# A change to a kernel

A Trainium2 kernel in raw Bass. Each change is traced through the code before it is run; then its result is given, and at the end why.

## The inputs

From the reference program:

~~~python
D_MODEL = 1024
BATCH = 1
SEQ = 128
DEPTH = 1
DEC_BATCH = 1
DEC_SEQ = 2048
PAST_LEN = 128
GRID_W = 64
D_MIX = D_MODEL
D_ATT = D_MIX // 2
D_CONV = D_MIX - D_ATT
HEAD_DIM = 64
V_DIM = 2 * HEAD_DIM
N_ATT_HEADS = D_ATT // V_DIM
CONV_W = 3
ROPE_FREQS = HEAD_DIM // 4
ROPE_BASE = 10000.0
Q_BLOCK = 128
EPS = 1e-6
SPLITS = (D_ATT, D_ATT, D_ATT, D_ATT, D_CONV, D_CONV, D_CONV, D_CONV)
D_IN = sum(SPLITS)
kernel_name = "hymba_diffattn_shortconv_dit_step"
_drawn_inputs = setup_inputs
def setup_inputs(seed: int = 0) -> dict:
    key = jax.random.key(seed)
    ks = jax.random.split(key, 20)
    f = jnp.float32
    nrm = lambda k, s, sc: jax.random.normal(k, s, f) * sc
    return {
        "x_prompt": nrm(ks[0], (BATCH, SEQ, D_MODEL), 1.0),
        "x_sample": nrm(ks[1], (DEC_BATCH, DEC_SEQ, D_MODEL), 1.0),
        "cache_k": nrm(ks[2], (DEC_BATCH, DEPTH, PAST_LEN, N_ATT_HEADS, 2, HEAD_DIM), 1.0),
        "cache_v": nrm(ks[3], (DEC_BATCH, DEPTH, PAST_LEN, N_ATT_HEADS, V_DIM), 1.0),
        "c": nrm(ks[4], (DEC_BATCH, D_MODEL), 1.0),
        "c_ctx": nrm(ks[5], (D_MODEL,), 1.0),
        "norm_w": 1.0 + nrm(ks[6], (DEPTH, D_MODEL), 0.02),
        "w_ada": nrm(ks[7], (DEPTH, D_MODEL, 3 * D_MODEL), 0.5 * D_MODEL ** -0.5),
        "b_ada": nrm(ks[8], (DEPTH, 3 * D_MODEL), 0.02),
        "w_in": nrm(ks[9], (DEPTH, D_MODEL, D_IN), D_MODEL ** -0.5),
        "q_norm_w": 1.0 + nrm(ks[10], (DEPTH, HEAD_DIM), 0.02),
        "k_norm_w": 1.0 + nrm(ks[11], (DEPTH, HEAD_DIM), 0.02),
        "lambda_q1": nrm(ks[12], (DEPTH, HEAD_DIM), 0.1),
        "lambda_k1": nrm(ks[13], (DEPTH, HEAD_DIM), 0.1),
        "lambda_q2": nrm(ks[14], (DEPTH, HEAD_DIM), 0.1),
        "lambda_k2": nrm(ks[15], (DEPTH, HEAD_DIM), 0.1),
        "subln_w": 1.0 + nrm(ks[16], (DEPTH, V_DIM), 0.02),
        "conv_w": nrm(ks[17], (DEPTH, CONV_W, D_CONV), CONV_W ** -0.5),
        "conv_b": nrm(ks[18], (DEPTH, D_CONV), 0.02),
        "w_out": nrm(ks[19], (DEPTH, D_MIX, D_MODEL), D_MIX ** -0.5),
    }
def setup_inputs(seed=0):
    import zlib
    import numpy as np
    out = dict(_drawn_inputs(seed))
    spreads = {}
    factors = {'cache_k': 8.0,
     'cache_v': 8.0,
     'norm_w': 2.843,
     'q_norm_w': 8.0,
     'k_norm_w': 2.739,
     'lambda_q1': 8.0,
     'lambda_k1': 4.597,
     'lambda_q2': 64.0,
     'lambda_k2': 8.0,
     'subln_w': 64.0,
     'conv_b': 26.682}
    for name, (base, spread) in spreads.items():
        noise = np.random.default_rng([zlib.crc32(name.encode()), seed]).standard_normal(out[name].shape)
        drawn = base * np.exp(spread * noise) if base else spread * noise
        out[name] = __import__('jax').numpy.asarray(drawn.astype(out[name].dtype))
    for name, factor in factors.items():
        out[name] = (out[name] * factor).astype(out[name].dtype)
    return out
~~~

## The kernel

This version passes the check below. Parts that the changes do not touch are left out, as marked.

~~~python
import math
from contextlib import ExitStack
import numpy as np
import concourse.bass as bass
from concourse import mybir
F32 = mybir.dt.float32
F32R = mybir.dt.float32r
ALU = mybir.AluOpType
ACT = mybir.ActivationFunctionType
AX = mybir.AxisListType
P = 128
D = 1024
DJ = D // P
SAMPLE, PROMPT, CACHE = 2048, 128, 128
T = SAMPLE + PROMPT
KEYS = SAMPLE + CACHE
KCOLS = KEYS + PROMPT
H = 4
HD = 64
N = 512
TG = T // N
GROUPS = [(g * N, N) for g in range(TG)] + [(SAMPLE, PROMPT)]
NG = len(GROUPS)
XG = 256
XGROUPS = [(g * XG, XG) for g in range(SAMPLE // XG)] + [(SAMPLE, PROMPT)]
KT = KEYS // P
TILES = T // P
EPS = 1e-6
LAM_INIT = 0.8 - 0.6 * math.exp(-0.3 * 0)
BANKS = 5
QK_UNITS = 2 * NG
CV = 5
CV_UNITS = CV * NG
QT = SAMPLE // P
ITS = H * QT // 4
TGROUPS = [(0, 4), (4, 4), (8, 4), (12, 4), (16, 1)]
PIECES = [(0, 1024), (1024, SAMPLE), (SAMPLE, KEYS)]
S_COMB, S_TR, S_PV, S_OUT = 2, 3, 5, 7
NT = H * QT
def wait(eng, sem, value):
    if isinstance(value, int) and value <= 0:
        return
    eng.wait_ge(sem, value)
def hymba_layer(nc, a):
    spill = {}
    for name, shape in (("k", [H, 2, P, KCOLS]), ("q", [H, 2, P, T]), ("v", [H, P, KT + 1, 2, P]),
                        ("ga", [H, P, T]), ("cv", [H, 2, P, T]), ("att", [H, P, T])):
        spill[name] = nc.dram_tensor(f"spill_{name}", shape, F32, kind="Internal").ap()
    ctx = ExitStack()
    with ctx:
        def sb(name, shape, dt=F32, c=ctx):
            return c.enter_context(nc.sbuf_tensor(name, shape, dt))
        def sem(name):
            return ctx.enter_context(nc.semaphore(name))
        ps = ctx.enter_context(nc.psum_tensor("ps", [P, 8, N], F32))
# ... lines 56 to 104 left out
            worw = sb("worw", [P, 2, DJ, P], F32, cctx)
# ... lines 106 to 126 left out
        gs, ccs, cc_, chi, clo = (scr[:, i * N:(i + 1) * N] for i in range(2, 7))
# ... lines 128 to 131 left out
        def useq(tg):
            c0, n = GROUPS[tg]
            return (up, 0, n) if tg == TG else (ub, c0, n)
# ... lines 135 to 142 left out
        stored = sem("stored")
        q_stored = [sem(f"q_stored{i}") for i in range(2)]
        aux_stored = sem("aux_stored")
# ... lines 146 to 159 left out
        w_lo = sem("w_lo")
        z_mm = sem("z_mm")
        z_used = sem("z_used")
# ... lines 163 to 172 left out
        cvc = sem("cvc")
        tapped = sem("tapped")
        s_p = sem("s_p")
        s_k = sem("s_k")
# ... lines 177 to 205 left out
        c_raw = [sem(f"c_raw{i}") for i in range(2)]
        c_whi = sem("c_whi")
        c_wlo = sem("c_wlo")
# ... lines 209 to 223 left out
        V_UNITS = TILES
        QK0 = V_UNITS
        CV0 = V_UNITS + H * QK_UNITS
        ALL = CV0 + H * CV_UNITS
        XN = len(XGROUPS)
        CHUNKS = 32
        QKC, CVC = 4, 12
        CV_SLOT = [4, 1, 2, 3, 0]
        CV_RAW = [0, 1, 0, 1, 0]
        def f32(ap):
            return ap.bitcast(F32)
        def r32(ap):
            return ap.bitcast(F32R)
        def v_tiles(g):
            return range(max(0, 2 * g - 3), 2 * g - 1) if g < XN else range(2 * g - 3, TILES)
        def trbank(g):
            cnt = TGROUPS[g][1]
            return ps[:, 5 + g % 2, 0:cnt * P] if g < 4 else ps[:, 4, 2 * P:(2 + cnt) * P]
        @block.sync
        def _(sp):
            def load_w(c, buf):
                sp.dma_start(raw[:, buf], a["w_in"][c]).then_inc(s_raw[buf], 16)
            sp.dma_start(cst[:], a["cst"]).then_inc(s_const, 16)
            sp.dma_start(small[:], a["small"]).then_inc(s_const, 16)
            sp.dma_start(lamv[:], a["lam"]).then_inc(s_const, 16)
            def load_ada(hf):
                wait(sp, mod_mm, hf - 1)
                sp.dma_start(wad[:, hf % 2], a["w_ada"][4 * hf:4 * hf + 4].rearrange("n p j c -> p n j c"))\
                    .then_inc(s_wada[hf % 2], 16)
# ... lines 253 to 259 left out
            for hl, src in ((0, vhi), (1, vlo)):
                sp.dma_start(spill["k"][:, hl, :, SAMPLE:KEYS].rearrange("h p t -> p h t"),
                             src.rearrange("p (h t) -> p h t", h=H)).then_inc(stored, 16)
            sp.dma_start(vraw, a["cache_v"]).then_inc(s_craw, 16)
            load_ada(2)
            sp.wait_ge(hi_ready, 2)
            sp.wait_ge(lo_ready, 2)
            for hl, src in ((0, vhi), (1, vlo)):
                sp.dma_start(spill["v"][:, :, KT - 1, hl, :].rearrange("h p e -> p h e"),
                             src.rearrange("p (h e) -> p h e", h=H)).then_inc(stored, 16)
            load_ada(3)
            sp.dma_start(xs[:, 1], a["xT"][:, :, XG:2 * XG]).then_inc(s_x[1], 16)
# ... lines 272 to 275 left out
            for c in range(2, 6):
                sp.wait_ge(w_lo, c - 1)
                load_w(c, c % 2)
            for g in range(1, XN + 1):
# ... lines 280 to 283 left out
                if g == 4:
                    sp.wait_ge(w_lo, 5)
                    load_w(6, 0)
                if g == XN:
                    sp.wait_ge(hlo_ready, XN)
                    sp.wait_ge(sum_mm, XN)
                    sp.dma_start(scr[:, 0:2 * T], a["rope"]).then_inc(s_rope, 16)
                for t in v_tiles(g):
                    sp.wait_ge(hi_ready, 2 + t + 1)
                    sp.wait_ge(z_used, t + 1)
                    for hl, src in ((0, vhi), (1, vlo)):
                        sp.dma_start(spill["v"][:, :, t if t < TILES - 1 else KT, hl, :].rearrange("h p e -> p h e"),
                                     src.rearrange("p (h e) -> p h e", h=H)).then_inc(stored, 16)
            sp.wait_ge(nv_ready, 1)
            sp.dma_start(a["new_v"], vraw).then_inc(aux_stored, 16)
            for h in range(H):
                for u in range(QK_UNITS):
                    c0, n = GROUPS[u % NG]
                    if u == 2:
                        sp.wait_ge(w_lo, 6 + 2 * h)
                        load_w(7 + 2 * h, 1)
                    if u == 7:
                        sp.wait_ge(w_lo, 7 + 2 * h)
                        load_w(8 + 2 * h, 0)
                    sp.wait_ge(q_hi, QK_UNITS * h + u + 1)
                    if u == NG - 1:
                        sp.dma_start(a["new_k"][h], qt1[u % 2][:, 0:n]).then_inc(aux_stored, 16)
                    sp.wait_ge(q_lo, QK_UNITS * h + u + 1)
                    dst = spill["k"] if u < NG else spill["q"]
                    col = c0 if u != NG - 1 else KEYS
                    for hl, src in ((0, qhi), (1, qlo)):
                        sp.dma_start(dst[h, hl, :, col:col + n], src[u % 2][:, 0:n]).then_inc(q_stored[u % 2], 16)
            for f in range(H):
                c = CVC + CV * f
                for tg in range(NG):
                    c0, n = GROUPS[tg]
                    if tg == 0:
                        sp.wait_ge(w_lo, c + 2)
                        load_w(c + 3, 1)
                        sp.wait_ge(w_lo, c + 3)
                        load_w(c + 4, 0)
                        if f + 1 < H:
                            sp.wait_ge(w_lo, c + 5)
                            load_w(c + 5, 0)
                            load_w(c + 6, 1)
                    sp.wait_ge(z_used, CV0 + CV_UNITS * f + CV * tg + 1)
                    sp.dma_start(spill["ga"][f, :, c0:c0 + n], gs[:, 0:n]).then_inc(aux_stored, 16)
                    for tc in ([] if tg == 0 else [tg - 1] if tg < TG else [TG - 1, TG]):
                        c0, n = GROUPS[tc]
                        sp.wait_ge(cvc, 4 + 6 * (NG * f + tc) + 6)
                        for hl, src in ((0, chi), (1, clo)):
                            sp.dma_start(spill["cv"][f, hl, :, c0:c0 + n], src[:, 0:n]).then_inc(stored, 16)
                if f + 1 < H:
                    sp.wait_ge(w_lo, c + 6)
                    load_w(c + 7, 0)
            sp.wait_ge(z_mm, ALL)
            sp.wait_ge(stored, 32 * (2 + V_UNITS))
            for i in range(2):
                sp.wait_ge(q_stored[i], 32 * H * QK_UNITS // 2)
            def load_q(t, head, col):
                for ver in range(2):
                    for hl in range(2):
                        half = HD * (hl ^ ver)
                        sp.dma_start(f32(qb[half:half + HD, t, ver]),
                                     spill["q"][head, hl, :, col:col + P].rearrange("(m d) t -> d m t", m=2))\
                            .then_inc(s_q[t], 16)
            def load_k(head):
                for hl in range(2):
                    sp.dma_start(f32(kb[HD * hl:HD * hl + HD, head % 2]),
                                 spill["k"][head, hl, :, 0:KEYS].rearrange("(m d) t -> d m t", m=2)).then_inc(s_k, 16)
            def load_v(head, part):
                j0, j1 = (0, 9) if part == 0 else (9, KT)
                sp.dma_start(f32(vb[:, j0:j1]), spill["v"][head, :, j0:j1]).then_inc(s_v[part], 16)
            def load_prompt():
                for head in range(H):
                    for hl in range(2):
                        for ver in range(2):
                            half = HD * (hl ^ ver)
                            sp.dma_start(f32(qp[half:half + HD, ver, 2 * head:2 * head + 2]),
                                         spill["q"][head, hl, :, SAMPLE:T].rearrange("(m d) t -> d m t", m=2))\
                                .then_inc(s_p, 16)
                        sp.dma_start(f32(kp[HD * hl:HD * hl + HD, 2 * head:2 * head + 2]),
                                     spill["k"][head, hl, :, KEYS:KCOLS].rearrange("(m d) t -> d m t", m=2))\
                            .then_inc(s_p, 16)
                sp.dma_start(f32(vp[:]), spill["v"][:, :, KT].rearrange("h p l e -> p h l e")).then_inc(s_p, 16)
            load_q(0, 0, 0)
            load_k(0)
            for t in range(1, 4):
                load_q(t, 0, t * P)
            load_v(0, 0)
            load_v(0, 1)
            sp.wait_ge(stored, 32 * (2 + V_UNITS + H * NG))
            sp.wait_ge(aux_stored, 16 * (1 + H + H * NG))
            load_prompt()
            for it in range(ITS):
                head = it // 4
                for t in range(4):
                    sp.wait_ge(s_pair, 4 * (4 * it + t + 1))
                    if it % 4 == 0 and t == 0 and head + 1 < H:
                        load_k(head + 1)
                    if it % 4 == 0 and head > 0 and t == 3:
                        sp.wait_ge(pv_mm, 4 * it - 1)
                        load_v(head, 0)
                    if it % 4 == 1 and head > 0 and t == 0:
                        sp.wait_ge(pv_mm, 4 * (it - 1))
                        load_v(head, 1)
                    if it + 1 < ITS:
                        load_q(t, (it + 1) // 4, ((it + 1) % 4) * 4 * P + t * P)
            def loads(tg):
                c0, n = GROUPS[tg]
                par = tg % 2
                wait(sp, c_lo, 4 * tg)
                if tg == 0:
                    sp.wait_ge(t_mm, 5 * NT)
                if tg < TG:
                    for i in range(2):
                        sp.wait_ge(att_stored[i], 16 * (ITS - 4 + tg + 1))
                else:
                    sp.wait_ge(aux_stored, 16 * (1 + H + H * NG + 1))
                sp.dma_start(atr[:, :, 0:n], spill["att"][:, :, c0:c0 + n].rearrange("h p t -> p h t")).then_inc(c_at, 16)
                sp.dma_start(gar[:, :, 0:n], spill["ga"][:, :, c0:c0 + n].rearrange("h p t -> p h t")).then_inc(c_at, 16)
                wait(sp, pv_mm, (NT - 2, NT, 0, 0, 0)[tg])
                wait(sp, o_mm, DJ * (tg - 1))
                for hl in range(2):
                    sp.dma_start(f32(mix[:, par, hl, H:DJ, 0:n]),
                                 spill["cv"][:, hl, :, c0:c0 + n].rearrange("f p t -> p f t")).then_inc(c_mix[par], 16)
                wait(sp, o_used, DJ * (tg - 1))
                if tg == 0:
                    sp.wait_ge(pv_mm, NT)
                    sp.wait_ge(aux_stored, 16 * (1 + H + H * NG + 1))
                    for i in range(2):
                        sp.wait_ge(att_stored[i], 16 * ITS)
                sp.dma_start(xr[:, par, :, 0:n], a["xT"][:, :, c0:c0 + n]).then_inc(c_x[par], 16)
            def load_wo(n):
                wait(sp, c_wlo, n - 1)
                sp.dma_start(worw[:, n % 2], a["w_out"][n]).then_inc(c_raw[n % 2], 16)
            for n in range(DJ):
                load_wo(n)
            loads(0)
            for tg in range(NG):
                if tg + 1 < NG:
                    loads(tg + 1)
                c0, n = GROUPS[tg]
                for o in range(DJ):
                    sp.wait_ge(o_used, DJ * tg + o + 1)
                    sp.dma_start(a["y"][o, :, c0:c0 + n], yo[:, o % 4, 0:n]).then_inc(o_st[o % 4], 16)
            for i in range(4):
                sp.wait_ge(o_st[i], 16 * 2 * NG)
        @block.gpsimd
        def _(pool):
            pool.memset(eps[:], EPS).then_inc(zr_ready, 1)
            pool.memset(lamc[:, 0:1], 1.0).then_inc(p_t1, 1)
            pool.wait_ge(s_rope, 16)
            def qk_unit(h, u, unit=True, lo=True):
                k = QK_UNITS * h + u
                b = u % 2
                if unit:
                    n = GROUPS[u % NG][1]
                    t1, t2 = qt1[b][:, 0:n], qt2[b][:, 0:n]
                    cols = slice(GROUPS[u % NG][0], GROUPS[u % NG][0] + n)
                    if u == NG + 1:
                        pool.wait_ge(aux_stored, 16 * (h + 2))
                    pool.wait_ge(z_used, QK0 + k + 1)
                    wait(pool, q_hi, k - 1)
                    wait(pool, q_lo, k - 1)
                    pool.tensor_tensor(t1, qzn[b][:, 0:n], cosT[:, cols], ALU.mult).then_inc(p_t1, 1)
                    pool.wait_ge(sh_ready, k + 1)
                    pool.tensor_tensor(t2, t2, sinT[:, cols], ALU.mult).then_inc(p_t2, 1)
                    pool.wait_ge(p_t1, 1 + k + 1)
                    pool.wait_ge(p_t2, k + 1)
                    pool.tensor_tensor(t1, t1, t2, ALU.add).then_inc(zr_ready, 1)
                if lo:
                    n = GROUPS[(u - 1) % NG][1]
                    pool.wait_ge(q_hi, k)
                    if u > 2 or not isinstance(h, int) or h > 0:
                        pool.wait_ge(q_stored[1 - b], 32 * (5 * h + (u - 3) // 2 + 1))
                    pool.tensor_tensor(r32(qlo[1 - b][:, 0:n]), qt1[1 - b][:, 0:n], qhi[1 - b][:, 0:n], ALU.subtract)\
                        .then_inc(q_lo, 1)
# ... lines 462 to 467 left out
            def bc(x):
                return x.rearrange("p (m o) -> p m o", o=1).to_broadcast([P, 2, 3])
            def three(x):
                return x.rearrange("p (m c) -> p m c", m=2)
# ... lines 472 to 489 left out
            def diffs(n, b):
                pool.wait_ge(gm_done, n + 1)
                pool.tensor_tensor(three(stt[:, b, 2, :]), bc(stt[:, b, 5, 2:4]), three(stt[:, b, 0, :]), ALU.subtract)\
                    .then_inc(d_done, 1)
# ... lines 494 to 501 left out
        def _(pe):
            def sums(k, n, lhsT, parts, bank):
                pe.wait_ge(sq_ready, k + 1)
                wait(pe, std_ready, k - 1)
                for j, part in enumerate(parts):
                    mm = pe.matmul(ps[:, bank, 0:n], lhsT, part, start=(j == 0), stop=(j == len(parts) - 1))
                mm.then_inc(sum_mm, 1)
            def passes(out, slot_of, rhs_of):
                todo = [(0, 0), (0, 1), (1, 0)]
                for i, (l, r) in enumerate((l, r) for _ in range(1) for l, r in todo):
                    for j in range(DJ):
                        mm = pe.matmul(out, slot_of(l, j), rhs_of(r, j),
                                       start=(i == 0 and j == 0), stop=(i == 2 and j == DJ - 1))
                mm.then_inc(z_mm, 1)
            pe.wait_ge(s_const, 48)
            def mod_turn(hf):
                pe.wait_ge(mod_cp, hf + 1)
                for i in range(4 * hf, 4 * hf + 4):
                    mm = pe.transpose(ps[:, 7, 2 * i:2 * i + 2], modr[0:2, i * P:(i + 1) * P], ident[0:2, 0:2])
                mm.then_inc(mod_tr, 1)
# ... lines 522 to 535 left out
            for g in range(XN):
                pe.wait_ge(hlo_ready, g + 1)
                if g == 0:
                    pe.wait_ge(w_lo, 4)
                for t in range(2 * g, min(2 * g + 2, TILES)):
                    wait(pe, z_used, t - 4)
                    passes(ps[:, t % BANKS, :], lambda l, j: hT[:, l, j, t * P:(t + 1) * P],
                           lambda r, j: w[:, 0:4, r, j, :])
# ... lines 544 to 546 left out
            def qk_sums(k, u):
                n = GROUPS[u % NG][1]
                sums(XN + k, n, blk, [qsq[u % 2][:, 0:n]], 5 + (XN + u) % 2)
            def qk_unit(h, u, last=True):
                c0, n = GROUPS[u % NG]
                k = QK_UNITS * h + u
                if u % NG == 0:
                    pe.wait_ge(w_lo, QKC + 2 * h + u // NG + 1)
                pe.wait_ge(z_used, QK0 + k - 4)
                passes(ps[:, (QK0 + u) % BANKS, 0:n], lambda l, j: w[:, 4 if u < NG else 0, l, j, :],
                       lambda r, j: hT[:, r, j, c0:c0 + n])
                if last:
                    qk_sums(k - 1, (u - 1) % QK_UNITS)
# ... lines 560 to 565 left out
            with pe.Fori(0, H) as f:
                for tg in range(NG):
                    c0, n = GROUPS[tg]
                    for s in range(CV):
                        if tg == 0:
                            pe.wait_ge(w_lo, CVC + CV * f + s + 1)
                        pe.wait_ge(z_used, CV0 + CV_UNITS * f + CV * tg + s - 4)
                        passes(ps[:, (CV0 + s) % BANKS, 0:n], lambda l, j: w[:, CV_SLOT[s], l, j, :],
                               lambda r, j: hT[:, r, j, c0:c0 + n])
            def prompt_scores():
                pe.wait_ge(s_p, 16 * (6 * H + 1))
                pe.wait_ge(exp_done, 4 * NT)
                for m in range(2 * H):
                    for ver in range(2):
                        mm = pe.matmul(ps[:, m // 4, (m % 4) * P:(m % 4 + 1) * P], qp[:, ver, m], kp[:, m],
                                       start=(ver == 0), stop=(ver == 1))
                mm.then_inc(pr_mm, 1)
            def prompt_transposes():
                pe.wait_ge(pr_v, 7)
                for h in range(H):
                    mm = pe.transpose(ps[:, 2, h * P:(h + 1) * P], ap_[:, h * P:(h + 1) * P], ident)
                mm.then_inc(pr_mm, 1)
            def prompt_product():
                pe.wait_ge(pr_v, 8)
                for h in range(H):
                    for i, (l, r) in enumerate(((0, 0), (0, 1), (1, 0))):
                        mm = pe.matmul(ps[:, 3, h * P:(h + 1) * P], vp[:, h, l], atp[:, r, h],
                                       start=(i == 0), stop=(i == 2))
                mm.then_inc(pr_mm, 1)
            def transposes(n, t, g):
                j0, cnt = TGROUPS[g]
                if g == 0:
                    pe.wait_ge(a_ready, 2 * (n + 1))
                    pe.wait_ge(a1_ready, n + 1)
                wait(pe, t_lo, 5 * n + g - 1 if g in (2, 3) else 5 * n if g == 4 else 5 * (n - 1) + g + 3)
                for i in range(cnt):
                    mm = pe.transpose(trbank(g)[:, i * P:(i + 1) * P], e0[:, t, (j0 + i) * P:(j0 + i + 1) * P], ident)
                mm.then_inc(t_mm, 1)
            def product(b, half, part):
                js = (range(0, 9), range(9, KT))[half]
                todo = [(j, l, r) for j in js for l, r in ((0, 0), (0, 1), (1, 0))]
                cut = [0] + [len(todo) * i // 3 for i in range(4)] if half == 0 else [len(todo) * i // 4 for i in range(5)]
                for i in range(cut[part], cut[part + 1]):
                    j, l, r = todo[i]
                    mm = pe.matmul(ps[:, 7, b * 2 * P:(b + 1) * 2 * P], vb[:, j, l], at[:, b, r, j, :],
                                   start=(half == 0 and i == 0), stop=(half == 1 and i == len(todo) - 1))
                if part == 3:
                    mm.then_inc(pv_mm, 1)
            def scores(it, t, out, m, k0, k1):
                for ver in range(2):
                    for c0 in range(k0, k1, N):
                        c1 = min(c0 + N, k1)
                        keys = kb[:, 0, m, c0:c1] if isinstance(it, int) else \
                            kb[:, bass.ds((it // 4) % 2, 1), m, c0:c1].rearrange("p o t -> p (o t)")
                        mm = pe.matmul(out[:, c0 - k0:c1 - k0], qb[:, t, ver, m], keys, start=(ver == 0), stop=(ver == 1))
                return mm
            def step(it, t, sc=True, tr=True, tr_last=True, pv=True):
                n = 4 * it + t
                for p in range(4):
                    if sc:
# ... lines 626 to 631 left out
                        scores(it, t, pair, p // 2, *PIECES[p % 2]).then_inc(s_pair, 1)
                    if p == 0 and tr_last:
                        if sc or n == NT:
                            pe.wait_ge(expc_done, n)
                        transposes(n - 1 - S_TR, (t - 1 - S_TR) % 4, 4)
                    if pv:
                        half = 1 - t % 2
                        b = 0 if t in (1, 2) else 1
                        if p == 1 - half:
                            pe.wait_ge(s_v[half], 16 * ((it + (2 if t == 0 else 3)) // 4))
                            if half == 0:
                                pe.wait_ge(t_lo, 5 * (n - 4) + 3)
                                wait(pe, att_evac, 2 * it - (2 if t == 1 else 1))
                            else:
                                pe.wait_ge(t_lo, 5 * (n - 4))
                        product(b, half, p)
                    if tr:
                        transposes(n - S_TR, (t - S_TR) % 4, p)
                    if sc and p == 1:
                        wait(pe, expc_done, n)
                        wait(pe, t_lo, 5 * (n - S_TR))
                        scores(it, t, ps[:, 4, 0:P], 0, SAMPLE, KEYS)
                        scores(it, t, ps[:, 4, P:2 * P], 1, SAMPLE, KEYS).then_inc(s_ctx, 1)
            for it in range(2):
                for t in range(4):
                    n = 4 * it + t
                    step(it, t, tr=n >= S_TR, tr_last=n > S_TR, pv=n >= S_PV)
            with pe.Fori(2, ITS) as it:
                for t in range(4):
                    step(it, t)
            prompt_scores()
            for n in range(NT, NT + S_PV):
                step(n // 4, n % 4, sc=False, tr=n < NT + S_TR, tr_last=n <= NT + S_TR)
                if n == NT + 1:
                    prompt_transposes()
                if n == NT + 2:
                    prompt_product()
            def csums(k, n):
                pe.wait_ge(c_sq, k + 1)
                wait(pe, c_std, k - 1)
                pe.matmul(ps[:, 6 + k % 2, 0:n], ones, csq[:, 0:n], start=True, stop=True).then_inc(c_sum, 1)
            for h in range(H):
                csums(h, GROUPS[0][1])
            for tg in range(NG):
                c0, n = GROUPS[tg]
                for o in range(DJ):
                    k = DJ * tg + o
                    if tg == 0:
                        pe.wait_ge(c_wlo, o + 1)
                    if o == 0:
                        pe.wait_ge(c_mix[tg % 2], 32 * (tg // 2 + 1))
                    wait(pe, o_used, k - 3)
                    for half, js in ((0, range(H, DJ)), (1, range(H))):
                        if o == 0 and half == 1:
                            pe.wait_ge(c_lo, H * (tg + 1))
                        for i, (l, r) in enumerate(((0, 0), (0, 1), (1, 0))):
                            for j in js:
                                mm = pe.matmul(ps[:, k % 4, 0:n], wo[:, o, l, j], mix[:, tg % 2, r, j, 0:n],
                                               start=(half == 0 and i == 0 and j == H),
                                               stop=(half == 1 and i == 2 and j == H - 1))
                    mm.then_inc(o_mm, 1)
# ... lines 693 to 695 left out
        def _(act):
# ... lines 697 to 701 left out
            act.activation(r32(vhi), vraw, ACT.Copy).then_inc(hi_ready, 1)
            def w_split(c, buf, slot, ordinal):
                act.wait_ge(s_raw[buf], 16 * (ordinal + 1))
                act.activation(w[:, slot, 0], raw[:, buf], ACT.Copy).then_inc(w_hi, 1)
            def v_hi(t):
                act.wait_ge(z_mm, t + 1)
                act.wait_ge(stored, 32 * (2 + t))
                act.activation(r32(vhi), ps[:, t % BANKS, :], ACT.Copy).then_inc(hi_ready, 1)
            def x_square(g):
                n = XGROUPS[g][1]
                act.wait_ge(s_x[g % 2], 16 * (g // 2 + 1))
                wait(act, sum_mm, g)
                if g == 0:
                    act.wait_ge(lo_ready, 2)
                act.activation(xsq[:, :, 0:n], xs[:, g % 2, :, 0:n], ACT.Square).then_inc(sq_ready, 1)
            def mod_copy(hf):
                act.wait_ge(mod_mm, hf + 1)
                act.activation(modr[0:2, hf * N:(hf + 1) * N], ps[0:2, hf % BANKS, :], ACT.Copy).then_inc(mod_cp, 1)
            act.wait_ge(s_craw, 32)
            act.wait_ge(stored, 32)
            act.activation(r32(vhi), vraw, ACT.Copy).then_inc(hi_ready, 1)
            mod_copy(0)
# ... lines 724 to 726 left out
            def x_root(g):
                n = XGROUPS[g][1]
                act.wait_ge(sum_mm, g + 1)
                wait(act, rstd_ready, g)
                act.activation(xstd[:, 0:n], ps[:, 5 + g % 2, 0:n], ACT.Sqrt, scale=1.0 / D, bias=eps[:])\
                    .then_inc(std_ready, 1)
# ... lines 733 to 760 left out
            for t in v_tiles(XN):
                v_hi(t)
            act.wait_ge(stored, 32 * (2 + V_UNITS))
            act.wait_ge(aux_stored, 16)
            def qk_unit(h, u, sq=True, root=True, hi=True):
                k = QK_UNITS * h + u
                b = u % 2
                if sq:
                    n = GROUPS[u % NG][1]
                    act.wait_ge(z_mm, QK0 + k + 1)
                    act.wait_ge(sum_mm, XN + k - 1)
                    act.activation(qsq[b][:, 0:n], ps[:, (QK0 + u) % BANKS, 0:n], ACT.Square).then_inc(sq_ready, 1)
                if root:
                    n = GROUPS[(u - 1) % NG][1]
                    act.wait_ge(sum_mm, XN + k)
                    act.wait_ge(z_used, QK0 + k - 2)
                    act.activation(qrs[1 - b][:, 0:n], ps[:, 5 + (XN + u - 1) % 2, 0:n], ACT.Sqrt,
                                   scale=1.0 / HD, bias=eps[:]).then_inc(std_ready, 1)
                if u == 1 and sq:
                    act.wait_ge(z_mm, QK0 + QK_UNITS * h)
                    w_split(QKC + 2 * h + 1, 1, 0, 2 + h)
                if u == 6:
                    act.wait_ge(z_mm, QK0 + QK_UNITS * h + NG)
                    w_split(QKC + 2 * h + 2, 0, 4, 3 + h)
                if hi:
                    n = GROUPS[(u - 2) % NG][1]
                    act.wait_ge(zr_ready, 1 + k - 1)
                    if u > 3 or not isinstance(h, int) or h > 0:
                        act.wait_ge(q_stored[b], 32 * (5 * h + (u - 4) // 2 + 1))
                    act.activation(r32(qhi[b][:, 0:n]), qt1[b][:, 0:n], ACT.Copy).then_inc(q_hi, 1)
            for u in range(QK_UNITS):
                qk_unit(0, u, root=u > 0, hi=u > 1)
            with act.Fori(1, H) as h:
                for u in range(QK_UNITS):
                    qk_unit(h, u)
            w_split(CVC + 1, 1, CV_SLOT[1], 6)
            qk_unit(H, 0, sq=False)
            qk_unit(H, 1, sq=False, root=False)
            act.wait_ge(q_lo, H * QK_UNITS)
            def conv(f, last):
                for s in range(1, CV):
                    if s == 1 and isinstance(f, int) and f == 0:
                        continue
                    act.wait_ge(z_mm, CV0 + CV_UNITS * f - 4 + s)
                    w_split(0, CV_RAW[s], CV_SLOT[s], {1: 6 + 2 * f, 2: 7 + 3 * f, 3: 7 + 2 * f, 4: 8 + 3 * f}[s])
                for tg in range(NG):
                    n = GROUPS[tg][1]
                    for s in range(2):
                        act.wait_ge(z_mm, CV0 + CV_UNITS * f + CV * tg + s + 1)
                        act.wait_ge(z_used, CV0 + CV_UNITS * f + CV * (tg - 1) + s + 1)
                        act.activation(sig[:, s, 0:n], ps[:, (CV0 + s) % BANKS, 0:n], ACT.Sigmoid).then_inc(sig_ready, 1)
                if not last:
                    w_split(0, 0, CV_SLOT[0], 9 + 3 * f)
            conv(0, False)
            with act.Fori(1, H - 1) as f:
                conv(f, False)
            conv(H - 1, True)
            def prompt_exp():
                act.wait_ge(pr_v, 2)
                act.activation(ep[:], ep[:], ACT.Exp).then_inc(pr_a, 1)
            def prompt_hi():
                act.wait_ge(pr_mm, 2)
                act.activation(atp[:, 0].rearrange("p h t -> p (h t)"), ps[:, 2, :], ACT.Copy).then_inc(pr_a, 1)
            def prompt_out():
                act.wait_ge(pr_mm, 3)
                act.activation(pro[:], ps[:, 3, :], ACT.Copy).then_inc(pr_a, 1)
                act.wait_ge(pr_a, 3)
                act.dma_start(spill["att"][:, :, SAMPLE:T].rearrange("h p t -> p h t"),
                              pro[:].rearrange("p (h t) -> p h t", h=H)).then_inc(aux_stored, 16)
            def wo_hi(n):
                act.wait_ge(c_raw[n % 2], 16 * (n // 2 + 1))
                act.activation(wo[:, n, 0], worw[:, n % 2], ACT.Copy).then_inc(c_whi, 1)
            def tr_hi(n, t, g):
                j0, cnt = TGROUPS[g]
                act.wait_ge(t_mm, 5 * n + g + 1)
                if g == 0 and t % 2 == 0:
                    wait(act, pv_mm, n - 2)
                act.activation(at[:, t // 2, 0, j0:j0 + cnt, (t % 2) * P:(t % 2 + 1) * P],
                               trbank(g).rearrange("p (j q) -> p j q", j=cnt), ACT.Copy).then_inc(t_hi, 1)
            def step(it, t, sc=True, scale=True, tr=True, tr_last=True, out=True):
                n = 4 * it + t
                b = t % 2
                for p in range(4):
                    m, c = p // 2, p % 2
                    if sc and p == 3:
                        act.wait_ge(mxc_done, n + 1)
                        wait(act, a_ready, 2 * (n - 1))
                        for mc in range(2):
                            dst = e0[:, t] if mc == 0 else e1[:, b]
                            em = act.activation(dst[:, SAMPLE:KEYS], ps[:, 4, mc * P:(mc + 1) * P], ACT.Exp,
                                                bias=stt[:, b, 0, 3 * mc + 2:3 * mc + 3],
# ... lines 852 to 868 left out
                    if out and p == 0:
                        pb = 1 if t == 1 else 0
                        pair = 2 * it - (3 if t == 1 else 2)
                        act.wait_ge(pv_mm, n - S_PV)
                        wait(act, att_stored[pb], 16 * (it - (2 if t == 1 else 1)))
                        act.activation(atto[:, pb], ps[:, 7, pb * 2 * P:(pb + 1) * 2 * P], ACT.Copy).then_inc(att_evac, 1)
                        act.wait_ge(att_evac, pair + 1)
# ... lines 876 to 933 left out
        def _(dve):
# ... lines 935 to 945 left out
            def cache_lo(i):
                dve.wait_ge(hi_ready, i + 1)
                dve.tensor_tensor(r32(vlo), vraw, vhi, ALU.subtract).then_inc(lo_ready, 1)
            cache_lo(0)
            cache_lo(1)
            def w_split(c, buf, slot):
                dve.wait_ge(w_hi, c + 1)
                dve.tensor_tensor(w[:, slot, 1], raw[:, buf], f32(w[:, slot, 0]), ALU.subtract).then_inc(w_lo, 1)
            def v_lo(t):
                dve.wait_ge(hi_ready, 2 + t + 1)
                dve.tensor_tensor(r32(vlo), ps[:, t % BANKS, :], vhi, ALU.subtract).then_inc(z_used, 1)
            def x_recip(g):
                n = XGROUPS[g][1]
                dve.wait_ge(std_ready, g + 1)
                wait(dve, xn_ready, g)
                dve.reciprocal(xrstd[:, 0:n], xstd[:, 0:n]).then_inc(rstd_ready, 1)
# ... lines 962 to 996 left out
            v_lo(TILES - 2)
            dve.wait_ge(z_mm, TILES)
            dve.wait_ge(hi_ready, 2 + TILES)
            dve.wait_ge(sum_mm, XN)
# ... lines 1001 to 1003 left out
            def qk_unit(h, u):
                n = GROUPS[u % NG][1]
                comp = 1 - u // NG
                k = QK_UNITS * h + u
                b = u % 2
                rs, zn = qrs[b][:, 0:n], qzn[b][:, 0:n]
                dve.wait_ge(std_ready, XN + k + 1)
                dve.reciprocal(rs, rs).then_inc(rstd_ready, 1)
                dve.wait_ge(rstd_ready, XN + k + 1)
                wait(dve, p_t1, k)
                wait(dve, sh_ready, k - 1)
                dve.scalar_tensor_tensor(zn, ps[:, (QK0 + u) % BANKS, 0:n], qks[:, comp:comp + 1], rs,
                                         ALU.mult, ALU.mult).then_inc(z_used, 1)
                wait(dve, zr_ready, k)
                dve.wait_ge(z_used, QK0 + k + 1)
                dve.tensor_copy(tick[:], eps[:])
                dve.stream_shuffle(qt2[b][:, 0:n], zn, [i ^ 16 for i in range(32)]).then_inc(sh_ready, 1)
                if u == 1:
                    w_split(QKC + 2 * h + 1, 1, 0)
                if u == 6:
                    w_split(QKC + 2 * h + 2, 0, 4)
            for u in range(QK_UNITS):
                qk_unit(0, u)
            with dve.Fori(1, H) as h:
                for u in range(QK_UNITS):
                    qk_unit(h, u)
            w_split(CVC + 1, 1, CV_SLOT[1])
            dve.wait_ge(q_lo, H * QK_UNITS)
            for i in range(2):
                dve.wait_ge(q_stored[i], 32 * H * QK_UNITS // 2)
            for i, z in enumerate((ub[:, 0:1], ub[:, SAMPLE + 1:SAMPLE + 2], up[:, 0:1], up[:, PROMPT + 1:PROMPT + 2])):
                dve.memset(z, 0.0).then_inc(cvc, 1)
            dve.wait_ge(cvc, 4)
            def conv_group(f, tg):
                seq, o, n = useq(tg)
                c0 = GROUPS[tg][0]
                base = 4 + 6 * (NG * f + tg)
                def wcol(i):
                    return cw[:, i:i + 1]
                dve.wait_ge(cvc, base)
                dve.tensor_scalar(cc_[:, 0:n], seq[:, o:o + n], wcol(0), wcol(3), ALU.mult, ALU.add).then_inc(cvc, 1)
                for i in (1, 2):
                    dve.wait_ge(cvc, base + i)
                    dve.scalar_tensor_tensor(cc_[:, 0:n], seq[:, o + i:o + i + n], wcol(i), cc_[:, 0:n],
                                             ALU.mult, ALU.add).then_inc(cvc, 1)
                dve.wait_ge(cvc, base + 3)
                dve.tensor_tensor(cc_[:, 0:n], cc_[:, 0:n], gcb[:, c0:c0 + n], ALU.mult).then_inc(cvc, 1)
                dve.wait_ge(cvc, base + 4)
                dve.wait_ge(stored, 32 * (2 + V_UNITS) + 32 * (NG * f + tg))
                dve.tensor_copy(r32(chi[:, 0:n]), cc_[:, 0:n]).then_inc(cvc, 1)
                dve.wait_ge(cvc, base + 5)
                dve.tensor_tensor(r32(clo[:, 0:n]), cc_[:, 0:n], chi[:, 0:n], ALU.subtract).then_inc(cvc, 1)
            def conv(f, last):
                dve.wait_ge(cvc, 4 + 6 * NG * f)
                dve.tensor_copy(cw[:, 0:4], taps[:, bass.ds(4 * f, 4)]).then_inc(tapped, 1)
                for s in range(2 if isinstance(f, int) and f == 0 else 1, CV):
                    w_split(CVC + CV * f + s, CV_RAW[s], CV_SLOT[s])
                for tg in range(NG):
                    c0, n = GROUPS[tg]
                    z0 = CV0 + CV_UNITS * f + CV * tg
                    z = [ps[:, (CV0 + s) % BANKS, 0:n] for s in range(CV)]
                    dve.wait_ge(sig_ready, 2 * (NG * f + tg) + 1)
                    dve.wait_ge(aux_stored, 16 * (1 + H) + 16 * (NG * f + tg))
                    dve.tensor_tensor(gs[:, 0:n], z[0], sig[:, 0, 0:n], ALU.mult).then_inc(z_used, 1)
                    dve.wait_ge(sig_ready, 2 * (NG * f + tg) + 2)
                    g = gcb[:, c0:c0 + n]
                    dve.tensor_tensor(g, z[1], sig[:, 1, 0:n], ALU.mult).then_inc(z_used, 1)
                    dve.wait_ge(z_mm, z0 + 3)
                    dve.wait_ge(z_used, z0 + 2)
                    dve.tensor_tensor(g, z[2], g, ALU.mult).then_inc(z_used, 1)
                    dve.wait_ge(z_mm, z0 + 4)
                    dve.tensor_copy(ccs[:, 0:n], z[3]).then_inc(z_used, 1)
                    dve.wait_ge(z_mm, z0 + 5)
                    dve.wait_ge(z_used, z0 + 4)
                    seq, o, _ = useq(tg)
                    dve.tensor_tensor(seq[:, o + 1:o + 1 + n], z[4], ccs[:, 0:n], ALU.mult).then_inc(z_used, 1)
                    dve.wait_ge(z_used, z0 + 5)
                    if tg == 1:
                        dve.wait_ge(tapped, f + 1)
                    for tc in ([] if tg == 0 else [tg - 1] if tg < TG else [TG - 1, TG]):
                        conv_group(f, tc)
                if not last:
                    w_split(CVC + CV * f + CV, 0, CV_SLOT[0])
            conv(0, False)
            with dve.Fori(1, H - 1) as f:
                conv(f, False)
            conv(H - 1, True)
            def maps(x):
                return x.rearrange("p (m t) -> p m t", m=2 * H)
            def wide(x):
                return x.rearrange("p (m o) -> p m o", o=1).to_broadcast([P, 2 * H, P])
            def prompt_maps():
                scores_p = maps(ps[:, 0:2, :].rearrange("p c n -> p (c n)"))
                dve.wait_ge(pr_mm, 1)
                dve.tensor_reduce(stp[:, 0], scores_p, AX.X, ALU.max).then_inc(pr_v, 1)
                dve.wait_ge(pr_v, 1)
                dve.tensor_tensor(maps(ep[:]), scores_p, wide(stp[:, 0]), ALU.subtract).then_inc(pr_v, 1)
                dve.wait_ge(pr_a, 1)
# ... lines 1102 to 1115 left out
            def prompt_lo():
                dve.wait_ge(pr_a, 2)
                dve.tensor_tensor(atp[:, 1].rearrange("p h t -> p (h t)"), ps[:, 2, :],
                                  f32(atp[:, 0]).rearrange("p h t -> p (h t)"), ALU.subtract).then_inc(pr_v, 1)
            def wo_lo(n):
                dve.wait_ge(c_whi, n + 1)
                dve.tensor_tensor(wo[:, n, 1], worw[:, n % 2], f32(wo[:, n, 0]), ALU.subtract).then_inc(c_wlo, 1)
            def tr_lo(n, t, g):
                j0, cnt = TGROUPS[g]
                dve.wait_ge(t_hi, 5 * n + g + 1)
                cols = slice((t % 2) * P, (t % 2 + 1) * P)
                dve.tensor_tensor(at[:, t // 2, 1, j0:j0 + cnt, cols], trbank(g).rearrange("p (j q) -> p j q", j=cnt),
                                  f32(at[:, t // 2, 0, j0:j0 + cnt, cols]), ALU.subtract).then_inc(t_lo, 1)
            def combine(n, t, c):
                k0, k1 = PIECES[c]
                dve.wait_ge(e1_done, 3 * n + (1 if c == 0 else 2))
                dve.scalar_tensor_tensor(e0[:, t, k0:k1], e0[:, t, k0:k1], stt[:, t % 2, 7, c:c + 1],
                                         e1[:, t % 2, k0:k1], ALU.mult, ALU.add).then_inc(a_ready, 1)
# ... lines 1134 to 1229 left out
def _constants():
    blk = np.zeros((P, P), np.float32)
    blk[:HD, :HD] = blk[HD:, HD:] = 1.0
    return np.stack([np.eye(P, dtype=np.float32), np.ones((P, P), np.float32), blk], axis=1)
def kernel(**inputs):
# ... lines 1235 to 1237 left out
    def cols(v):
        return np.ascontiguousarray(v.reshape(-1, P).T)
# ... lines 1240 to 1248 left out
    small = np.concatenate([
        cols(x["norm_w"][0]), np.tile(x["q_norm_w"][0], 2)[:, None], np.tile(x["k_norm_w"][0], 2)[:, None],
# ... lines 1251 to 1270 left out
    aps = {k[3:]: nc.dram_tensor(k, v.shape, mybir.dt.from_np(v.dtype), kind="ExternalInput").ap()
           for k, v in arrays.items()}
    for name, shape in (("y", [DJ, P, T]), ("new_k", [H, P, PROMPT]), ("new_v", [P, H * P])):
        aps[name] = nc.dram_tensor(f"out_{name}", shape, F32, kind="ExternalOutput").ap()
# ... lines 1275 to 1282 left out
~~~

## The check

Each version is built for the chip and then run in the instruction-level simulator with its race detector on. The run must end, and the outputs must be finite and agree with the reference within bounds. A version can fail by a data race, a semaphore race, a deadlock, NaN or inf, wrong values, a read of memory that it has not written, or a refusal by the build. The simulator fills memory that was never written with NaN and refuses most reads of bytes that still belong to an earlier tile.

## Change 1, to the kernel above

~~~diff
--- before.py
+++ after.py
@@ -313,33 +313,6 @@
                     col = c0 if u != NG - 1 else KEYS
                     for hl, src in ((0, qhi), (1, qlo)):
                         sp.dma_start(dst[h, hl, :, col:col + n], src[u % 2][:, 0:n]).then_inc(q_stored[u % 2], 16)
-            for f in range(H):
-                c = CVC + CV * f
-                for tg in range(NG):
-                    c0, n = GROUPS[tg]
-                    if tg == 0:
-                        sp.wait_ge(w_lo, c + 2)
-                        load_w(c + 3, 1)
-                        sp.wait_ge(w_lo, c + 3)
-                        load_w(c + 4, 0)
-                        if f + 1 < H:
-                            sp.wait_ge(w_lo, c + 5)
-                            load_w(c + 5, 0)
-                            load_w(c + 6, 1)
-                    sp.wait_ge(z_used, CV0 + CV_UNITS * f + CV * tg + 1)
-                    sp.dma_start(spill["ga"][f, :, c0:c0 + n], gs[:, 0:n]).then_inc(aux_stored, 16)
-                    for tc in ([] if tg == 0 else [tg - 1] if tg < TG else [TG - 1, TG]):
-                        c0, n = GROUPS[tc]
-                        sp.wait_ge(cvc, 4 + 6 * (NG * f + tc) + 6)
-                        for hl, src in ((0, chi), (1, clo)):
-                            sp.dma_start(spill["cv"][f, hl, :, c0:c0 + n], src[:, 0:n]).then_inc(stored, 16)
-                if f + 1 < H:
-                    sp.wait_ge(w_lo, c + 6)
-                    load_w(c + 7, 0)
-            sp.wait_ge(z_mm, ALL)
-            sp.wait_ge(stored, 32 * (2 + V_UNITS))
-            for i in range(2):
-                sp.wait_ge(q_stored[i], 32 * H * QK_UNITS // 2)
             def load_q(t, head, col):
                 for ver in range(2):
                     for hl in range(2):
@@ -366,19 +339,55 @@
                                      spill["k"][head, hl, :, KEYS:KCOLS].rearrange("(m d) t -> d m t", m=2))\
                             .then_inc(s_p, 16)
                 sp.dma_start(f32(vp[:]), spill["v"][:, :, KT].rearrange("h p l e -> p h l e")).then_inc(s_p, 16)
-            load_q(0, 0, 0)
-            load_k(0)
-            for t in range(1, 4):
-                load_q(t, 0, t * P)
-            load_v(0, 0)
-            load_v(0, 1)
+            def start_attention():
+                sp.wait_ge(z_mm, ALL)
+                sp.wait_ge(stored, 32 * (2 + V_UNITS))
+                for i in range(2):
+                    sp.wait_ge(q_stored[i], 32 * H * QK_UNITS // 2)
+                load_q(0, 0, 0)
+                load_k(0)
+                for t in range(1, 4):
+                    load_q(t, 0, t * P)
+                load_v(0, 0)
+                load_v(0, 1)
+            for f in range(H):
+                c = CVC + CV * f
+                for tg in range(NG):
+                    c0, n = GROUPS[tg]
+                    if tg == 0:
+                        sp.wait_ge(w_lo, c + 2)
+                        load_w(c + 3, 1)
+                        sp.wait_ge(w_lo, c + 3)
+                        load_w(c + 4, 0)
+                        if f + 1 < H:
+                            sp.wait_ge(w_lo, c + 5)
+                            load_w(c + 5, 0)
+                            load_w(c + 6, 1)
+                    sp.wait_ge(z_used, CV0 + CV_UNITS * f + CV * tg + 1)
+                    sp.dma_start(spill["ga"][f, :, c0:c0 + n], gs[:, 0:n]).then_inc(aux_stored, 16)
+                    if f == H - 1 and tg == TG:
+                        start_attention()
+                    for tc in ([] if tg == 0 else [tg - 1] if tg < TG else [TG - 1, TG]):
+                        c0, n = GROUPS[tc]
+                        sp.wait_ge(cvc, 4 + 6 * (NG * f + tc) + 6)
+                        for hl, src in ((0, chi), (1, clo)):
+                            sp.dma_start(spill["cv"][f, hl, :, c0:c0 + n], src[:, 0:n]).then_inc(stored, 16)
+                if f + 1 < H:
+                    sp.wait_ge(w_lo, c + 6)
+                    load_w(c + 7, 0)
             sp.wait_ge(stored, 32 * (2 + V_UNITS + H * NG))
             sp.wait_ge(aux_stored, 16 * (1 + H + H * NG))
             load_prompt()
+            def load_wo(n):
+                wait(sp, c_wlo, n - 1)
+                sp.dma_start(worw[:, n % 2], a["w_out"][n]).then_inc(c_raw[n % 2], 16)
             for it in range(ITS):
                 head = it // 4
                 for t in range(4):
                     sp.wait_ge(s_pair, 4 * (4 * it + t + 1))
+                    if it == 4 * (H - 1) and t == 0:
+                        load_wo(0)
+                        load_wo(1)
                     if it % 4 == 0 and t == 0 and head + 1 < H:
                         load_k(head + 1)
                     if it % 4 == 0 and head > 0 and t == 3:
@@ -414,10 +423,7 @@
                     for i in range(2):
                         sp.wait_ge(att_stored[i], 16 * ITS)
                 sp.dma_start(xr[:, par, :, 0:n], a["xT"][:, :, c0:c0 + n]).then_inc(c_x[par], 16)
-            def load_wo(n):
-                wait(sp, c_wlo, n - 1)
-                sp.dma_start(worw[:, n % 2], a["w_out"][n]).then_inc(c_raw[n % 2], 16)
-            for n in range(DJ):
+            for n in range(2, DJ):
                 load_wo(n)
             loads(0)
             for tg in range(NG):
@@ -652,6 +658,7 @@
                         wait(pe, t_lo, 5 * (n - S_TR))
                         scores(it, t, ps[:, 4, 0:P], 0, SAMPLE, KEYS)
                         scores(it, t, ps[:, 4, P:2 * P], 1, SAMPLE, KEYS).then_inc(s_ctx, 1)
+            pe.wait_ge(z_used, ALL)
             for it in range(2):
                 for t in range(4):
                     n = 4 * it + t
@@ -798,11 +805,9 @@
             qk_unit(H, 1, sq=False, root=False)
             act.wait_ge(q_lo, H * QK_UNITS)
             def conv(f, last):
-                for s in range(1, CV):
-                    if s == 1 and isinstance(f, int) and f == 0:
-                        continue
+                for s in range(2, CV):
                     act.wait_ge(z_mm, CV0 + CV_UNITS * f - 4 + s)
-                    w_split(0, CV_RAW[s], CV_SLOT[s], {1: 6 + 2 * f, 2: 7 + 3 * f, 3: 7 + 2 * f, 4: 8 + 3 * f}[s])
+                    w_split(0, CV_RAW[s], CV_SLOT[s], {2: 7 + 3 * f, 3: 7 + 2 * f, 4: 8 + 3 * f}[s])
                 for tg in range(NG):
                     n = GROUPS[tg][1]
                     for s in range(2):
@@ -811,6 +816,8 @@
                         act.activation(sig[:, s, 0:n], ps[:, (CV0 + s) % BANKS, 0:n], ACT.Sigmoid).then_inc(sig_ready, 1)
                 if not last:
                     w_split(0, 0, CV_SLOT[0], 9 + 3 * f)
+                    act.wait_ge(z_mm, CV0 + CV_UNITS * f + CV_UNITS - 3)
+                    w_split(0, 1, CV_SLOT[1], 8 + 2 * f)
             conv(0, False)
             with act.Fori(1, H - 1) as f:
                 conv(f, False)
@@ -1056,7 +1063,7 @@
             def conv(f, last):
                 dve.wait_ge(cvc, 4 + 6 * NG * f)
                 dve.tensor_copy(cw[:, 0:4], taps[:, bass.ds(4 * f, 4)]).then_inc(tapped, 1)
-                for s in range(2 if isinstance(f, int) and f == 0 else 1, CV):
+                for s in range(2, CV):
                     w_split(CVC + CV * f + s, CV_RAW[s], CV_SLOT[s])
                 for tg in range(NG):
                     c0, n = GROUPS[tg]
@@ -1071,19 +1078,21 @@
                     dve.wait_ge(z_mm, z0 + 3)
                     dve.wait_ge(z_used, z0 + 2)
                     dve.tensor_tensor(g, z[2], g, ALU.mult).then_inc(z_used, 1)
+                    if tg == TG and not last:
+                        w_split(CVC + CV * f + CV, 0, CV_SLOT[0])
                     dve.wait_ge(z_mm, z0 + 4)
                     dve.tensor_copy(ccs[:, 0:n], z[3]).then_inc(z_used, 1)
                     dve.wait_ge(z_mm, z0 + 5)
                     dve.wait_ge(z_used, z0 + 4)
                     seq, o, _ = useq(tg)
                     dve.tensor_tensor(seq[:, o + 1:o + 1 + n], z[4], ccs[:, 0:n], ALU.mult).then_inc(z_used, 1)
+                    if tg == TG and not last:
+                        w_split(CVC + CV * f + CV + 1, 1, CV_SLOT[1])
                     dve.wait_ge(z_used, z0 + 5)
                     if tg == 1:
                         dve.wait_ge(tapped, f + 1)
                     for tc in ([] if tg == 0 else [tg - 1] if tg < TG else [TG - 1, TG]):
                         conv_group(f, tc)
-                if not last:
-                    w_split(CVC + CV * f + CV, 0, CV_SLOT[0])
             conv(0, False)
             with dve.Fori(1, H - 1) as f:
                 conv(f, False)
~~~

### Trace

1. The diff, hunk by hunk.
 - SP: the conv loop moves below the loader definitions. The waits on `z_mm`, `stored` and `q_stored`, with the first loads of `qb`, `kb` and `vb`, become `start_attention()`, called at f=3, tg=4 between the `ga` store and the last two `cv` stores.
 - SP: `load_wo(0)` and `load_wo(1)` (`worw`, `c_raw`) move to it=12, t=0. The later loop starts at 2.
 - PE: `pe.wait_ge(z_used, ALL)` is added before attention.
 - ACT: the s=1 split moves from the start of each f to the end of the previous one (`w` slot 1, `raw[1]`, `w_hi`).
 - DVE: the same move for s=1. Both next-f splits now sit inside tg=4, before the last conv groups (`w_lo`).

2. Constants. V_UNITS=17, QK_UNITS=10, CV0=17+40=57, CV_UNITS=25, ALL=157, NG=5, TG=4. Conv chunk numbers are c=12+5f. Slots are [4,1,2,3,0] and raw halves [0,1,0,1,0].

3. Does SP deadlock in `start_attention`? For f=3, CV0+25f=132. SP reaches tg=4 and waits for `z_used` 132+20+1=153, so DVE has finished group 3 and its conv group 2. It then needs `z_mm` 157. PE's last unit (tg=4, s=4) waits for `z_used` 132+20+4-4=152, already reached. The units s=0..3 need 148..151. PE therefore finishes with no help from SP. `q_stored` needs 32*4*10//2=640 per parity, and DVE already waited for that before its conv phase. The call returns.

4. Can DVE be starved by the delayed `cv` stores? DVE's conv group 3 waits `stored` for `32 * (2 + V_UNITS) + 32 * (NG * f + tg)` with tg=3. Groups 0, 1 and 2 were stored at SP's tg=1, 2, 3. Group 4 needs group 3's store, which SP issues straight after the attention loads. Those loads have no wait inside them, so no cycle forms. `chi` and `clo` keep their producer wait, `cvc` 4+6*(5f+tc)+6, and the DVE overwrite guard on `stored`.

5. Are the spill reads complete? `load_q(0,0,0)` and `load_k(0)` read q and k after all q/k stores, by the two full `q_stored` counts. The cache and v stores were counted at 32*19=608. Later conv stores increment the same semaphore, so could 608 be met by the wrong increments? DVE passed a wait for `stored` 608 before its first conv write to `chi`. The first conv store depends on that write through `cvc`, so the first 608 belong to earlier stores. `load_prompt()` still waits for all `stored` and `aux_stored`. Closed.

6. PSUM at the start of attention. The early loads let PE reach `scores` before DVE has read the last conv banks. Scores write banks 0 to 4, exactly the conv banks. The line `pe.wait_ge(z_used, ALL)` needs 157, and the last increment is the product reading `z[4]`. ACT's sigmoid reads precede the DVE products through `sig_ready`. Total increments are 17+40+100=157, so the value is reachable and no later DVE conv instruction reads PSUM. Closed.

7. ACT splits and ordinals. Old s=1 for f=1 used ordinal 6+2=8. The new one at the end of f=0 uses 8+0=8. For f=2: 10 against 8+2=10; for f=3: 12 against 8+4=12. At f=0 the s=1 chunk is number 13, split before conv with ordinal 6. The last conv call has `last` true and prefetches nothing, so chunks end at 31 as CHUNKS=32 requires.

8. Is slot 1 free when ACT overwrites it? PE's last use in f is tg=4, s=1, giving `z_mm` CV0+25f+22. The wait is `CV0 + CV_UNITS * f + CV_UNITS - 3`, the same 22. Slot 4 is covered by the sigmoid waits for 21 and 22. DVE's low halves follow through `w_hi`, since `w_split` waits c+1. For f=0 these are `w_hi` 18 for chunk 17 and 19 for chunk 18. Both slots are free.

9. Raw halves. For f=0, c=12: SP loads chunk 17 to half 0 and 18 to half 1 after `w_lo` 17, so chunks 15 and 16 are both split. Chunk 19 goes to half 0 after `w_lo` 18, meaning chunk 17 has been read; `w_hi` behind it covers ACT's read. Chunk 20 goes to half 1 after `w_lo` 19 (chunk 18 split). The middle trip f=1 shifts each by 5. Orders match.

10. Does DVE's split inside tg=4 hang? It waits for ACT's split of c+5. ACT needs its tg=4 sigmoids: `z_mm` 21 and 22, `z_used` offsets 16 and 17, all before the DVE split. The load of c+5 was issued at tg=0. For c+6, ACT needs offset 22 in `z_mm`; PE needs `z_used` offset 17. Neither waits for DVE's fourth product. SP's wait for `w_lo` c+6 follows the conv groups and is already satisfied.

11. PE now starts f+1 before DVE's last conv groups of f. Unit s=0 waits for `z_used` CV0+25(f+1)-4, the release of bank slot 0 by tg=4, and s=1..4 likewise wait for offsets 22 to 25. Only `hT` and `w` are read. The sigmoid of the new f waits for the previous group's `z_used`, so `sig` is consumed first. `cw` stays in DVE order, guarded by the `cvc` wait and `tapped`. No race appears.

12. `worw`. At it=12, t=0 SP has seen `s_pair` 4*49=196, so the first query tile of head 3 is done. PE reads head 3 keys from `kb[:, 1]`, and the last reads of `kb[:, 0]`, by head 2, came earlier in PE order; the Trainium skill page "TensorE: Matmul & The Clock Gate" states that matmuls complete in program order. No later load targets `kb[:, 0]`, because head+1 is 4. An overlay of the 8192-byte `worw` on that 17408-byte half would be safe. An overlay on `qb` or `kb[:, 1]` would race. The allocations that settle what it overlays are in left-out lines.
 `c_raw` counts are unchanged: chunks 0 and 1 give 16 each, chunk 2 waits for `c_wlo` 1.

13. Early writes to `qb`, `kb`, `vb`. Formerly the `cvc` waits for groups 3 and 4 came before them; now only `z_mm` 157 does, plus `z_used` 153. The first head loads are safe over `hT` and `w`: PE's reads are done. They would race over `ub`, `gcb`, `ccs` or `cc_`, still used by DVE. The sizes: `hT` is 2*8*2176*4=139264 bytes, while `qb`+`kb`+`vb` take 8192+34816+17408=60416, so they can lie inside it. The placement lines are left out and settle this; no printed line shows a clash. ACT's `e0`/`e1` writes follow DVE's maxima, which come after conv in DVE's queue; the code between is partly left out (`step`).

14. Weighing. Counts, ordinals, banks, slots and the SP order all close, with no fault certain on any schedule. The riskiest new access is the attention load in `start_attention`, closed for `hT`/`w` by `sp.wait_ge(z_mm, ALL)` and for PSUM by `pe.wait_ge(z_used, ALL)`. The remaining doubt is the unseen SBUF overlay, here and for `worw`; a failure would most likely be a data race. The forecast is a pass.

Verdict before the run: it passes the check (chance of passing: 77 in 100).

### Result

The version passed the check.

## Why change 1 passed

A near version failed with a data race:

~~~text
PsumBankConflict: PSUM bank conflict (core 0): PE WRITE(ps) and the earlier DVE READ(ps) both use PSUM bank 0, partitions 0-31, and nothing orders them: the earlier instruction is DVE instruction #475 and engine PE is only synchronized with DVE instructions through #472.
Prior Instruction I-8263 : DVE TensorCopy wait:S[z_mm]>=156 out=[dt.float32@scr_set+1536:[[8000, 128], [1, 128]]] in=[dt.float32@ps_set:[[4096, 128], [1, 128]]]  update:S[z_used]++1
[cut]
~~~

From that version to this one:

~~~diff
--- before.py
+++ after.py
@@ -659,4 +659,5 @@
                         scores(it, t, ps[:, 4, 0:P], 0, SAMPLE, KEYS)
                         scores(it, t, ps[:, 4, P:2 * P], 1, SAMPLE, KEYS).then_inc(s_ctx, 1)
+            pe.wait_ge(z_used, ALL)
             for it in range(2):
                 for t in range(4):
~~~

The riskiest place is the hand-over of PSUM banks 0 to 4 from convolution to attention. `start_attention()` now runs before the last two `cv` groups, once SP has seen `z_used` 57+75+20+1=153 and `z_mm` 157. Its loads let PE start scores while DVE may still read convolution results: `z_mm` 157 says that PE has written the banks, not that DVE has read them.

The near version shows this. Its message names a PE write against DVE #475, a TensorCopy that waits `z_mm` 156. That is `dve.tensor_copy(ccs[:, 0:n], z[3])` at f=3, tg=4: z0=152, bank 60%5=0. The copy raises `z_used` to 156, while PE was ordered only through #472, which fits the `gs` product that raises it to 153.

The only line that differs is `pe.wait_ge(z_used, ALL)`. ALL is 157, reached by the product that reads `z[4]`, DVE's last read of convolution PSUM. In the earlier kernel SP issued the attention loads after the `cvc` waits of the last groups, which follow those reads in DVE's chain.

The deciding rule, from the message, is that two engines on one PSUM bank and the same partitions must be ordered; the PSUM skill page likewise calls for semaphores by bank and quadrant. A chip was not run.

The trace in hindsight. The forecast was right, and step 6 decided it: it named the conflict and the closing line that the near run confirms. Two statements are false.

Step 1: "the last two `cv` stores". Two groups remain, with two DMAs each, so four stores.

Step 13: "now only `z_mm` 157 does, plus `z_used` 153". SP has also passed `cvc` 4+6*17+6=112 for group 2, `stored` 608 and `q_stored` 640.

The other recounted numbers hold. Steps 12 and 13 left the overlays of `worw`, `qb`, `kb` and `vb` open on left-out lines; the pass settles those for the simulated run only. Step 6's score banks partly rested on left-out lines; the message confirms bank 0.

To carry over. When loads for the next phase are issued earlier, check that its first PSUM writer waits for the last reader's semaphore (`z_used`), not just for the last matmul's (`z_mm`), because the old order may have come from waits that the move left behind.
